# A change to a kernel

A Trainium2 kernel in raw Bass. Each change is traced through the code before it is run; then its result is given, and at the end why.

## The inputs

From the reference program:

~~~python
D_MODEL = 1024
BATCH = 1
SEQ = 1024
DEPTH = 1
DEC_BATCH = 8
DEC_SEQ = 4
PAST_LEN = 512
PAGE_SIZE = 128
H_M = 4
DK_M = 128
DV_M = 128
W_M = H_M * DV_M
H_F = 8
DH_F = 64
W_F = H_F * DH_F
D_FF = -(-8 * D_MODEL // (3 * 256)) * 256
PLE_DIM = 256
CHUNK = 128
Q_BLOCK = 128
EPS = 1e-6
F_SCALE = DH_F ** -0.5
K_SCALE_M = DK_M ** -0.5
SPLIT_SIZES = (W_M, W_M, W_M, W_M, H_M, H_M, W_F, W_F, W_F, H_F, D_MODEL, D_MODEL)
D_IN = sum(SPLIT_SIZES)
kernel_name = 'mlstm_fox_gated_hybrid_step'
_drawn_inputs = setup_inputs
def setup_inputs(seed: int = 0) -> dict:
    key = jax.random.key(seed)
    ks = iter(jax.random.split(key, 48))
    f32 = jnp.float32
    def nrm(shape, scale):
        return jax.random.normal(next(ks), shape, f32) * scale
    n_pages = PAST_LEN // PAGE_SIZE
    n_used = DEC_BATCH * n_pages
    n_pool = n_used + n_used // 4
    page_table = jax.random.permutation(next(ks), n_pool)[:n_used].reshape(DEC_BATCH, n_pages).astype(jnp.int32)
    return {
        'x_prompt': nrm((BATCH, SEQ, D_MODEL), 1.0),
        'x_sample': nrm((DEC_BATCH, DEC_SEQ, D_MODEL), 1.0),
        'p_prompt': nrm((DEPTH, BATCH, SEQ, PLE_DIM), 1.0),
        'p_sample': nrm((DEPTH, DEC_BATCH, DEC_SEQ, PLE_DIM), 1.0),
        'cache_k': nrm((DEPTH, n_pool, PAGE_SIZE, H_F, DH_F), 1.0),
        'cache_v': nrm((DEPTH, n_pool, PAGE_SIZE, H_F, DH_F), 1.0),
        'cache_logf': jax.nn.log_sigmoid(2.5 + nrm((DEPTH, n_pool, PAGE_SIZE, H_F), 1.0)),
        'state_C': nrm((DEPTH, DEC_BATCH, H_M, DK_M, DV_M), 0.1),
        'state_n': nrm((DEPTH, DEC_BATCH, H_M, DK_M), 0.1),
        'state_m': nrm((DEPTH, DEC_BATCH, H_M), 1.0),
        'page_table': page_table,
        'g_mix': 1.0 + nrm((DEPTH, D_MODEL), 0.02),
        'w_in': nrm((DEPTH, D_MODEL, D_IN), D_MODEL ** -0.5),
        'b_mi': nrm((DEPTH, H_M), 0.1),
        'b_mf': jnp.linspace(3.0, 6.0, H_M, dtype=f32)[None, :] + nrm((DEPTH, H_M), 0.1),
        'b_ff': jnp.linspace(1.0, 4.0, H_F, dtype=f32)[None, :] + nrm((DEPTH, H_F), 0.1),
        'g_mh': 1.0 + nrm((DEPTH, H_M, DV_M), 0.02),
        'g_qn': 1.0 + nrm((DEPTH, DH_F), 0.02),
        'g_kn': 1.0 + nrm((DEPTH, DH_F), 0.02),
        'w_pa': nrm((DEPTH, W_M, D_MODEL), W_M ** -0.5),
        'w_pb': nrm((DEPTH, W_F, D_MODEL), W_F ** -0.5),
        'w_out': nrm((DEPTH, D_MODEL, D_MODEL), D_MODEL ** -0.5),
        'g_ffn': 1.0 + nrm((DEPTH, D_MODEL), 0.02),
        'w_gu': nrm((DEPTH, D_MODEL, 2 * D_FF), D_MODEL ** -0.5),
        'w_down': nrm((DEPTH, D_FF, D_MODEL), D_FF ** -0.5),
        'g_ple': 1.0 + nrm((DEPTH, D_MODEL), 0.02),
        'w_ple_gate': nrm((DEPTH, D_MODEL, D_MODEL), D_MODEL ** -0.5),
        'w_ple_proj': nrm((DEPTH, PLE_DIM, D_MODEL), PLE_DIM ** -0.5),
    }
def setup_inputs(seed=0):
    import zlib
    import numpy as np
    out = dict(_drawn_inputs(seed))
    spreads = {}
    factors = {'g_mh': 8.0, 'g_qn': 8.0, 'g_kn': 2.798, 'g_ffn': 4.319, 'g_ple': 8.0}
    for name, (base, spread) in spreads.items():
        noise = np.random.default_rng([zlib.crc32(name.encode()), seed]).standard_normal(out[name].shape)
        drawn = base * np.exp(spread * noise) if base else spread * noise
        out[name] = jnp.asarray(drawn.astype(out[name].dtype))
    for name, factor in factors.items():
        out[name] = (out[name] * factor).astype(out[name].dtype)
    return out
~~~

## The kernel

This version passes the check below. Parts that the changes do not touch are left out, as marked.

~~~python
from contextlib import ExitStack
import concourse.bass as bass
from concourse import mybir
F32 = mybir.dt.float32
F32R = mybir.dt.float32r
BF16 = mybir.dt.bfloat16
I32 = mybir.dt.int32
ALU = mybir.AluOpType
ACT = mybir.ActivationFunctionType
AX = mybir.AxisListType
P = 128
D = 1024
KC = D // P
SEQ = 1024
DB, DS = 8, 4
NS = DB * DS
T = SEQ + NS
NT = 3
TW = T // NT
HT = T // 4
HM, DM = 4, 128
HF, DH = 8, 64
W = 512
NCH = SEQ // P
PAGES, PAGE = 4, 128
# ... lines 26 to 31 left out
GB = 4
# ... lines 33 to 35 left out
def program(nc, a, o):
    ctx = ExitStack()
    with ctx:
        def at(name, kb, shape, dt=F32):
            return nc.alloc_sbuf_tensor_at(name, shape, dt, offset=BASE + kb)
# ... lines 41 to 45 left out
        ROOM = 212800
        b01 = [ctx.enter_context(nc.psum_tensor(f"bank{i}", [P, 512], F32)) for i in range(2)]
        PAIR = [ctx.enter_context(nc.psum_tensor(f"pair{i}", [P, 1024], F32)) for i in range(3)]
        BANK = b01 + [PAIR[i][:, j * 512:(j + 1) * 512] for i in range(3) for j in range(2)]
# ... lines 50 to 176 left out
        XR = at("XR", ROOM - KC * T * 4, [P, KC, T])
# ... lines 178 to 198 left out
        raw, wha, wla, gs, after = [], [], [], [], []
# ... lines 200 to 206 left out
        t_base = top[0]
# ... lines 208 to 216 left out
        hst5 = at("hst5", t_base + (KC + HM) * T * 4, [P, HM, T])
# ... lines 218 to 221 left out
        rv = [at("rv0", rv_at, [P, TW]), at("rv1", rv_at + TW * 4, [P, TW]), take("rv2", [P, TW])]
        assert top[0] <= attn_consts_end, top[0]
        sqt = tmp
        rvB = at("rvB", attn_consts, [P, T])
        FSZ = 4 * HT * 2 * 4
        xfh, xfl = [], []
# ... lines 228 to 230 left out
        wfh = take("wfh", [P, 7, 4 * P], F32R)
        wfl = take("wfl", [P, 7, 4 * P], F32R)
# ... lines 233 to 235 left out
        t1_at = t_base - 2 * KC * P * 4 * 2 - 256 - 2 * FSZ
        assert s_end <= t1_at
        for f, where in enumerate((t_base, t_base + 2 * FSZ, t_base + 4 * FSZ, t_base + 6 * FSZ, t1_at, late, late + 2 * FSZ)):
            xfh.append(at(f"xfh{f}", where, [P, 4, 2 * HT], F32R))
            xfl.append(at(f"xfl{f}", where + FSZ, [P, 4, 2 * HT], F32R))
        t3x_at = t1_at + 2 * FSZ
        t3x = at("t3x", t3x_at, [P, 4, 2 * HT])
# ... lines 243 to 248 stand in the diff
        pTl = take("pTl", [P, 2, T], F32R)
        pjh = take("pjh", [P, 2, D], F32R)
# ... lines 251 to 256 left out
        s1 = at("s1", rv_at, [P, 2, HT])
        top[0] = attn_consts
        v6 = take("v6", [P, 2, HT])
        v7 = take("v7", [P, 2, HT])
        assert top[0] <= attn_consts_end
        top[0] = ROOM - KC * T * 4
        sg1 = take("sg1", [P, 2, HT])
        up1 = take("up1", [P, 2, HT])
        up2 = take("up2", [P, 2, HT])
        sg2 = take("sg2", [P, 2, HT])
        hst = [take(f"hst{j}", [P, 2, 2 * HT]) for j in range(2)]
        assert top[0] <= ROOM - KC * T * 2
        pjs = at("pjs", wf_end, [P, 3, TW])
        wdr, wdh, wdl, hbr, hbh, hbl = [], [], [], [], [], []
        for j, (where, h_where) in enumerate(((t3x_at, wf_end), (t1_at, t1_at + 3 * D * 4), (late, late + 3 * D * 4))):
            wdr.append(at(f"wdr{j}", where, [P, D]))
            wdh.append(at(f"wdh{j}", where + D * 4, [P, D], F32R))
# ... lines 274 to 298 left out
        def lg_bank(i):
            at = i % 2 * 512 if i < 4 else 0
            return pA[:, at:at + (i + 1) * P]
        def tp_bank(i):
            at = i % 2 * 512 if i < 4 else 0
# ... lines 304 to 381 left out
        qs_done = sem("qs_done")
# ... lines 383 to 386 left out
        u_mm = sem("u_mm")
# ... lines 388 to 468 left out
        rv_done = again("rv_done")
# ... lines 470 to 478 left out
        pj_outa = again("pj_outa")
        pj_st = [again(f"pj_st{i}") for i in range(3)]
        ra_ld = [again("ra_ld0"), again("ra_ld1")]
        ws_done = again("ws_done")
        wf_hi = again("wf_hi")
        wf_lo = again("wf_lo")
        xnorm = again("xnorm")
        t3_done = again("t3_done")
        t1_done = again("t1_done")
        t2_done = again("t2_done")
        t4_done = again("t4_done")
        xf_hi = again("xf_hi")
        xf_lo = [again(f"xf_lo{i}") for i in range(7)]
        p_mm = again("p_mm")
        s1_done = again("s1_done")
        ev_done = again("ev_done")
        g1_done = again("g1_done")
        sl2_done = again("sl2_done")
        h1_done = again("h1_done")
        h2_done = again("h2_done")
        hf_st = [again("hf_st0"), again("hf_st1")]
# ... lines 500 to 525 left out
        XTILES = NCH + 1
# ... lines 527 to 540 left out
        TAIL = (2, 2)
        IN3 = sum(sum(x) for x in FILL) + sum(TAIL)
# ... lines 543 to 568 stand in the diff
            if n % NFF == NFF - 1:
                eng.wait_ge(dn_mm, KC * (n // NFF + 1))
            else:
                eng.wait_ge(kd_mm, n + 1 - n // NFF)
        def bank_down(c):
            return BANK[(c + 6) % 8][:, 0:TW]
        def bank_gate(v):
            return BANK[(6, 7, 0, 1)[v % 4]][:, 0:TW]
        def bank_proj(u):
# ... lines 578 to 592 stand in the diff
            return range(FIRST + halves_before(g, i) // 6, FIRST + (halves_before(g, i) + FILL[g][i]) // 6)
        FILL_END = FIRST + halves_before(HF - 1, NCH) // 6, FIRST + IN3 // 6
        block = ctx.enter_context(nc.Block())
        @block.sync
        def _(sp):
# ... lines 598 to 606 left out
            def store_unit(u):
                i = u % XTILES
                rows = trows(i)
                sp.wait_ge(unit_out, u + 1)
                sp.dma_start(plane(u // XTILES)[i * P:i * P + rows, :], stage[0:rows, u % 3]).then_inc(unit_st[u % 3], 16)
# ... lines 612 to 690 left out
            def load_qk(g):
                if g:
                    sp.wait_ge(qk_lo, 2 * g)
                rows = slice(g * DH, (g + 1) * DH)
# ... lines 695 to 708 left out
            def load_pages(g, first, last):
                for n in range(first, last):
                    at_p = g * GB * PAGES + n
# ... lines 712 to 783 left out
            for c in range(2, KC):
# ... lines 785 to 791 left out
                if c >= 4:
                    k = 2 * (c - 4)
                    sp.dma_start(XR[:, k:k + 2, :], a["xT"].rearrange("(k p) t -> p k t", p=P)[:, k:k + 2, :]).then_inc(xr_in, 16)
# ... lines 795 to 804 left out
            def store_x(c):
                sp.wait_ge(x5_done, 3 * c + 6)
                sp.dma_start(o["xS"][c * P:(c + 1) * P, :], XR[:, c, :]).then_inc(xs_st, 16)
            def load_hidden(n):
                for j in range(2):
                    cols = slice(j * FF + n * P, j * FF + (n + 1) * P)
                    sp.dma_start(rawG[:] if n == 0 and j == 0 else rawA[n % 2][:, j], chunked("w_gu")[:, :, cols]).then_inc(ra_ld[n % 2], 16)
            def store_hidden(n):
                sp.wait_ge(h1_done, 2 * n + 2)
# ... lines 814 to 820 stand in the diff
                    sp.wait_ge(a_mm, 36)
                    sp.dma_start(pin[:], a["pT"].rearrange("(k p) t -> p k t", p=P)).then_inc(p_in, 16)
                    sp.dma_start(pjr[:], chunked("w_ple_proj")).then_inc(pj_in, 16)
                    sp.wait_ge(t_done, 30)
                    load_hidden(0)
# ... lines 826 to 828 left out
                store_x(c)
            for u in range(NT * KC):
# ... lines 831 to 849 stand in the diff
                sp.dma_start(wdr[j][:], a["w_down"][0][k * P:(k + 1) * P, :]).then_inc(wd_in[j], 16)
                if t == 0:
                    sp.wait_ge(hf_st[k % 2], 32 * (k // 2 + 1))
# ... lines 853 to 859 stand in the diff
            def load_proj(v):
                t, c = v // KC, v % KC
# ... lines 862 to 873 left out
            store_hidden(PAIRS - 2)
            load_down(1)
            load_down(2)
            store_hidden(PAIRS - 1)
            for n in range(3, STEPS):
                load_down(n)
                if n == 3:
                    for j in range(2):
                        sp.wait_ge(hf_st[j], 16 * PAIRS)
                    sp.wait_ge(xs_st, 16 * KC)
                    sp.dma_start(XR[:], o["xS"].rearrange("(k p) t -> p k t", p=P)).then_inc(xr2_in, 16)
# ... lines 885 to 900 left out
        def _(pool):
# ... lines 902 to 1014 left out
            for n in range(10):
                if n < 2:
                    pool.wait_ge(f_mm, 3 * (FIRST + CHUNKS - 1 + n))
                elif n < 6:
# ... lines 1019 to 1024 left out
                if n == 1:
                    pool.wait_ge(h5_in, 16)
                    for h in range(HM):
                        nc.gpsimd.tensor_tensor(rvm[:, h, :], hst5[:, h, :], hst5[:, h, :], ALU.mult).then_inc(hsq, 1)
# ... lines 1029 to 1033 left out
            def add_squares(n):
# ... lines 1035 to 1037 left out
                nc.gpsimd.tensor_tensor(rv[t][:], rv[t][:], sqt[:, t, :], ALU.add).then_inc(sum5, 1)
            for c in range(KC - 2):
                for t in range(NT):
                    add_squares(NT * c + t)
                pool.wait_ge(o_mm, NT * c + 9)
# ... lines 1043 to 1079 stand in the diff
                if c == 1:
                    if t == 2:
                        pool.wait_ge(ss7_mm, 1)
                    nc.gpsimd.tensor_tensor(sqs[:, t % 2, :], sqa[:, 0, :], sqa[:, 1, :], ALU.add).then_inc(sq7, 1)
                else:
                    pool.wait_ge(sq7, 7 * t + c - 1)
                    nc.gpsimd.tensor_tensor(sqs[:, t % 2, :], sqs[:, t % 2, :], sqa[:, c % 4, :], ALU.add).then_inc(sq7, 1)
            for n in range(STEPS):
                pool.wait_ge(wd_hi, n + 1)
                nc.gpsimd.tensor_tensor(wdl[n % 3][:], wdr[n % 3][:], wdh[n % 3][:].bitcast(F32), ALU.subtract).then_inc(wd_lo, 1)
                if n >= 8 and n % 4 == 0 and n < 40:
                    j = n // 4 - 2
                    pool.wait_ge(gw_hi, j + 1)
                    nc.gpsimd.tensor_tensor(gwl[:, j], gwr[j % 2][:], gwh[:, j].bitcast(F32), ALU.subtract).then_inc(gw_lo, 1)
                for t, first in ((0, NFF + 3), (1, 2 * NFF + 3)):
                    if first < n < first + KC:
                        add_square7(t, n - first)
# ... lines 1097 to 1100 left out
        def _(act):
# ... lines 1102 to 1126 left out
            def unit_evac(u):
                rows = trows(u % XTILES)
# ... lines 1129 to 1265 left out
            def high_qk(g, which):
# ... lines 1267 to 1269 left out
                dst, src = ((qst, qd), (khh, kd))[which]
# ... lines 1271 to 1290 left out
            for g in range(HF):
                for i in range(NCH):
# ... lines 1293 to 1299 left out
                    done = halves_before(g, i)
# ... lines 1301 to 1304 left out
            done = halves_before(HF - 1, NCH)
# ... lines 1306 to 1345 left out
            for n in range(HM * NT):
                h, t = n // NT, n % NT
                act.wait_ge(hss_mm, n + 1)
                nc.scalar.activation(rvm[:, h, t * TW:(t + 1) * TW], BANK[4 + n % 4][:, 0:TW], ACT.Ln, scale=1.0 / DM, bias=epsc[:]).then_inc(hln, 1)
# ... lines 1350 to 1355 left out
            for h in range(HM):
                act.wait_ge(hm_done, h + 1)
                nc.scalar.copy(acth[:, h, :], rvm[:, h, :]).then_inc(hm_hi, 1)
                if h < 3:
                    sigmoid5(5 + h)
            with act.Fori(0, 2) as g:
                for c in range(4):
                    act.wait_ge(g5_in[c % 2], g * 32 + 16 * (c // 2) + 80)
                    nc.scalar.activation(gs[c % 2][:], gs[c % 2][:], ACT.Sigmoid).then_inc(g5_sig, 1)
                    for t in range(NT):
                        act.wait_ge(t_done, g * 12 + 3 * c + t + 1 + 6)
                        act.sem_inc(spare, 1)
# ... lines 1368 to 1380 stand in the diff
                    for k in range(2):
                        nc.scalar.copy(pTh[:, k, :], pin[:, k, :]).then_inc(pt7_hi, 1)
                if c == 2:
                    act.wait_ge(pj_in, 16)
                    for k in range(2):
                        nc.scalar.copy(pjh[:, k, :], pjr[:, k, :]).then_inc(pj_hi, 1)
# ... lines 1387 to 1393 stand in the diff
                    act.wait_ge(sum5, 3 * c + t + 1)
                    nc.scalar.activation(sqt[:, t, :], XR[:, c, cut(t)], ACT.Square).then_inc(sq5, 1)
            for t in range(NT):
                act.wait_ge(ss5_mm, t + 1)
                nc.scalar.activation(rv[t][:], BANK[4 + t][:, 0:TW], ACT.Ln, scale=1.0 / D, bias=epsc[:]).then_inc(act_own, 1)
            for t in range(NT):
                act.wait_ge(act_own, 5 + t + 1)
                nc.scalar.activation(rvB[:, cut(t)], rv[t][:], ACT.Exp, scale=-0.5).then_inc(rv_done, 1)
            def proj_out(u):
# ... lines 1403 to 1440 stand in the diff
                for s in range(2):
                    act.wait_ge(ev_done, event(n, "c11", s))
                    nc.scalar.activation(sg1[:, s], sg1[:, s], ACT.Silu).then_inc(g1_done, 1)
                if more:
                    for f in range(2, 7):
                        high_weight(n + 1, f)
                for s in range(2):
                    act.wait_ge(ev_done, event(n, "g2", s))
                    nc.scalar.activation(sg2[:, s], sg2[:, s], ACT.Silu).then_inc(sl2_done, 1)
            def square7(t, c):
                act.wait_ge(x6_done, KC * t + c + 1)
                x = XR[:, c, cut(t)]
# ... lines 1453 to 1457 left out
            def rms7(t):
                act.wait_ge(ss7_mm, t + 1)
                nc.scalar.activation(rv7[:, t], BANK[2 + t // 2][:, 0:TW], ACT.Ln, scale=1.0 / D, bias=epsc[:]).then_inc(act_own, 1)
# ... lines 1461 to 1496 left out
        def _(dve):
# ... lines 1498 to 1723 left out
            def low_t(g, u):
# ... lines 1725 to 1729 left out
                nc.vector.tensor_tensor(tl[at_c].rearrange("p a t -> p (a t)"), tmp[:, t, :],
                                        th[at_c].rearrange("p a t -> p (a t)").bitcast(F32), ALU.subtract).then_inc(t_lo, 1)
            with dve.Fori(0, 2) as g:
                own.enter(g, 12)
                for u in range(12):
# ... lines 1735 to 1741 left out
                    own.step(nc.vector.tensor_tensor(tmp[:, t, :], BANK[u % 4][:, 0:TW], gs[c % 2][:, t * TW:(t + 1) * TW], ALU.mult))
                    nc.vector.tensor_tensor(tmp[:, t, :], tmp[:, t, :], tpart[:, bass.ds(g * 4 + c, 1), t * TW:(t + 1) * TW].rearrange("p a t -> p (a t)"),
                                            ALU.add).then_inc(t_done, 1)
# ... lines 1745 to 1747 left out
                own.leave(2)
            dve.wait_ge(xr_in, 64)
# ... lines 1750 to 1760 stand in the diff
                        dve.wait_ge(pt7_hi, k + 1)
                        nc.vector.tensor_tensor(pTl[:, k, :], pin[:, k, :], pTh[:, k, :].bitcast(F32), ALU.subtract).then_inc(pt7_lo, 1)
                if c == 3:
# ... lines 1764 to 1782 stand in the diff
                nc.vector.tensor_copy(pjs[:, u % 3, :], bank_proj(u)).then_inc(pj_outd, 1)
            dve.wait_ge(rv_done, NT)
            dve.wait_ge(xs_st, 16 * KC)
# ... lines 1786 to 1845 stand in the diff
                    dve.wait_ge(ev_done, event(n, "v7", s))
                    if n:
                        dve.wait_ge(h2_done, 2 * n - 1 + s)
                    nc.vector.tensor_tensor(up2[:, s], v7[:, s], bank_p(n, 4, s), ALU.add).then_inc(ev_done, 1)
                    nc.vector.tensor_tensor(v6[:, s], v6[:, s], bank_p(n, 4, s), ALU.add).then_inc(ev_done, 1)
                for s in range(2):
                    dve.wait_ge(p_mm, at_p + 10 + s)
                    if n:
                        dve.wait_ge(h1_done, 2 * n - 1 + s)
                    nc.vector.tensor_tensor(up1[:, s], v7[:, s], bank_p(n, 5, s), ALU.add).then_inc(ev_done, 1)
                if n >= 2:
                    dve.wait_ge(hf_st[n % 2], 32 * (n // 2))
                for s in range(2):
                    dve.wait_ge(g1_done, 2 * n + s + 1)
                    dve.wait_ge(ev_done, event(n, "u1", s))
                    nc.vector.tensor_tensor(hst[n % 2][:, 0, sub(s)], sg1[:, s], up1[:, s], ALU.mult).then_inc(h1_done, 1)
                for s in range(2):
                    dve.wait_ge(p_mm, at_p + 12 + s)
                    dve.wait_ge(ev_done, event(n, "w", s))
                    nc.vector.tensor_tensor(sg2[:, s], v6[:, s], bank_p(n, 6, s), ALU.add).then_inc(ev_done, 1)
            hidden2(PAIRS - 1)
# ... lines 1867 to 1910 left out
        def _(pe):
# ... lines 1912 to 1915 left out
            def unit(u, squares=0):
                q, i = u // XTILES, u % XTILES
                rows = trows(i)
# ... lines 1919 to 1956 left out
            for u in range(2 * XTILES, 3 * XTILES):
                if u == 2 * XTILES + 2:
                    pe.wait_ge(rows_done, 1)
                    for i in range(XTILES):
                        bank, c = (3, i) if i < 5 else (4, i - 5)
                        rows = trows(i)
# ... lines 1963 to 2143 left out
            def values4(g):
                pe.wait_ge(pt4_done, g + 1)
                nc.tensor.matmul(BANK[2 + g][:], pT4[0:NS, PAGES, :], v4[:], start=True, stop=False)
                for i in range(PAGES):
                    for b in range(GB):
                        rows = slice(b * NS, (b + 1) * NS)
# ... lines 2150 to 2220 left out
            with pe.Fori(0, KC // 2) as g:
                for u in range(6):
# ... lines 2223 to 2229 left out
                    product(BANK[u % 3][:, 0:TW], chunks8((wha, wla), j), [lambda k, b=b: b[:, k, t * TW:(t + 1) * TW] for b in (th, tl)],
                            range(KC)).then_inc(o_mm, 1)
            def sums5():
                pe.wait_ge(sum5, 3 * KC + 3)
                for t in range(NT):
                    nc.tensor.matmul(BANK[4 + t][:, 0:TW], ones[:], rv[t][:], start=True, stop=True).then_inc(ss5_mm, 1)
            pe.wait_ge(pt7_lo, 2)
            pe.wait_ge(pj_lo, 2)
            for u in range(NT * KC):
# ... lines 2239 to 2241 left out
                if u >= 4:
                    projected(pe, u - 4)
                product(bank_proj(u), [lambda k, b=b: b[:, k, c * P:(c + 1) * P] for b in (pjh, pjl)],
                        [lambda k, b=b: b[:, k, cut(t)] for b in (pTh, pTl)], range(2)).then_inc(pj_mm, 1)
                if u == 2:
# ... lines 2247 to 2277 stand in the diff
                t, k = n // NFF, n % NFF
                pe.wait_ge(wd_lo, n + 1)
                pe.wait_ge(hb_lo, n + 1)
                for c in range(KC):
                    if n == 0:
                        pe.wait_ge(ev_done, event(PAIRS - 1, ("w", "u1", "g2", "v7")[c // 2], c % 2))
                    elif k == 0 and t == 2 and c < 4:
                        pe.wait_ge(pgn, 5 + c)
                    elif k == 0 and t:
# ... lines 2287 to 2294 left out
            def gates7(t):
                pe.wait_ge(x6_done, KC * (2 if t else 1) + 5 + t // 2)
                pe.wait_ge(sq7, 7 * t + 7)
                nc.tensor.matmul(BANK[2 + t // 2][:, 0:TW], ones[:], sqs[:, t % 2, :], start=True, stop=True).then_inc(ss7_mm, 1)
# ... lines 2299 to 2323 left out
ROWS = ("rows", (3 * HM + HF, T))
def kernel(**inputs):
# ... lines 2326 to 2329 left out
    arrays, ins, outs = {}, {}, {}
# ... lines 2331 to 2341 left out
        ins[name] = nc.dram_tensor(f"in_{name}", x.shape, mybir.dt.from_np(x.dtype), kind="ExternalInput").ap()
    for name, shape in OUTS:
        outs[name] = nc.dram_tensor(f"out_{name}", shape, F32, kind="ExternalOutput").ap()
    for name, shape in SCRATCH:
        outs[name] = nc.dram_tensor(f"scratch_{name}", shape, F32, kind="Internal").ap()
    outs["rows"] = nc.dram_tensor("scratch_rows", ROWS[1], F32, kind="Internal").ap()
# ... lines 2348 to 2354 left out
~~~

## The check

Each version is built for the chip and then run in the instruction-level simulator with its race detector on. The run must end, and the outputs must be finite and agree with the reference within bounds. A version can fail by a data race, a semaphore race, a deadlock, NaN or inf, wrong values, a read of memory that it has not written, or a refusal by the build. The simulator fills memory that was never written with NaN and refuses most reads of bytes that still belong to an earlier tile. The race detector takes semaphore waits and drains, with what follows from them, as order. Queue order serves between TensorE's matmuls and transposes, except in the row-tile case below; on another engine it does not order a compute instruction's write after an earlier compute instruction's read, whatever the distance. It also counts as data races, when nothing orders them, two engines on one PSUM bank and 32-partition quadrant, reads included; two matmuls from different row tiles of one tiling mode into one bank and quadrant; and two Pool instructions in which different Q7 cores both read or both write the same 16 partitions, the cores being counted from each operand's start partition. A wait on an engine's compute instruction covers its earlier compute instructions. Most reads of SBUF or PSUM bytes last written under another tensor's name are refused, padding included.

## Change 1, to the kernel above

~~~diff
--- before.py
+++ after.py
@@ -243,6 +243,7 @@
         rawA = [at("rawA0", t_base - 2 * KC * P * 4, [P, 2, KC, P]), at("rawA1", t_base - 4 * KC * P * 4, [P, 2, KC, P])]
         assert t3x_at + FSZ <= t_base - 2 * KC * P * 4
         rawG = at("rawG", after[0], [P, KC, P])
+        hst0 = at("hst_first", t_base - 2 * KC * P * 4, [P, 2, 2 * HT])
         assert t_base - KC * P * 4 >= after[1]
         top[0] = late
         pTh = take("pTh", [P, 2, T], F32R)
@@ -543,26 +544,33 @@
         UNITS4 = 3 * CHUNKS - IN3 // 2
         assert IN3 % 6 == 0 and UNITS4 == 18
         PAIRS, STEPS = NFF, NT * NFF
-        HIGHS = [(f, i) for i in range(4) for f in (0, 2, 3)] + [(f, i) for f in (1, 4, 6, 5) for i in range(4)]
-        def half(k, h):
-            return XR[:, k, :].rearrange("p (t h i) -> p h t i", t=NT, h=2)[:, h]
+        HIGHS = [(x, m) for x in ("b11", "b21", "b12", "t3", "b22", "t2", "t4", "t1") for m in range(2)]
+        FORM = {"b11": 0, "t2": 1, "b21": 2, "t3": 3, "b12": 4, "t1": 4, "t4": 5, "b22": 6}
+        PJ_DVE = 5
+        def weights_before(n):
+            return 7 * n - 3 if n else 0
+        def products_before(n):
+            return 14 * n - 6 if n else 0
+        def x_form(x, m):
+            if x == "t3":
+                return t3x[:, 2 * m:2 * m + 2].rearrange("p k (t i) -> p k t i", t=NT)
+            first, h = {"b11": (0, 0), "t2": (0, 0), "b12": (0, 1), "t1": (0, 1), "b21": (4, 0), "t4": (4, 0), "b22": (4, 1)}[x]
+            return XR[:, first + 2 * m:first + 2 * m + 2, :].rearrange("p k (t h i) -> p h k t i", t=NT, h=2)[:, h]
+        def split_form(buf, x, m):
+            return buf[FORM[x]][:, 2 * m:2 * m + 2].rearrange("p k (t i) -> p k t i", t=NT)
         def thirds(x):
             return x.rearrange("p (t i) -> p t i", t=NT)
-        def b11(i):
-            return half(i, 0)
-        def b12(i):
-            return half(i, 1)
-        def b21(i):
-            return half(4 + i, 0)
-        def b22(i):
-            return half(4 + i, 1)
         def blocks_of(n):
             gate, up = rawA[n % 2][:, 0] if n else rawG, rawA[n % 2][:, 1]
             return gate[:, 0:4], gate[:, 4:], up[:, 0:4], up[:, 4:]
         def weight_form(n, f):
             a11, a12, a21, a22 = blocks_of(n)
+            if n == 0:
+                return (a11, a12, a21, a22)[f]
             s2, s3 = (sx[:, j].rearrange("p (k n) -> p k n", k=4) for j in range(2))
             return (a11, s2, a12, s3, a21, a22, a12)[f]
+        def weight_slot(n, f):
+            return f if n else 3 + f
         def sub(s):
             return slice(s * HT, (s + 1) * HT)
         def stepped(eng, n):
@@ -578,15 +586,17 @@
             return BANK[(3, 7, 0, 1)[u % 4]][:, 0:TW]
         def bank_p(n, f, s):
             return BANK[(14 * n + 2 * f + s) % 8][:, 0:HT]
+        def bank_first(h, up, s):
+            return BANK[(6 + 4 * h + 2 * up + s) % 8][:, 0:HT]
         EVENTS = [("v6", 0), ("v6", 1), ("c11", 0), ("c11", 1), ("v7", 0), ("v7", 1), ("u2", 0), ("w", 0), ("u2", 1), ("w", 1),
                   ("u1", 0), ("u1", 1), ("g2", 0), ("g2", 1)]
         def event(n, what, s):
-            return 14 * n + EVENTS.index((what, s)) + 1
+            return 14 * (n - 1) + EVENTS.index((what, s)) + 1
         def projected(eng, u):
-            if u < 8:
+            if u < PJ_DVE:
                 eng.wait_ge(pj_outd, u + 1)
             else:
-                eng.wait_ge(pj_outa, u - 7)
+                eng.wait_ge(pj_outa, u - PJ_DVE + 1)
         def halves_before(g, i):
             return sum(sum(x) for x in FILL[:g]) + sum(FILL[g][:i])
         def chunks_ended(g, i):
@@ -814,7 +824,7 @@
                 sp.wait_ge(h2_done, 2 * n + 2)
                 rows = o["hf"][n * P:(n + 1) * P, :].rearrange("p (t h i) -> p h t i", t=NT, h=2)
                 for h in range(2):
-                    sp.dma_start(rows[:, h], thirds(hst[n % 2][:, h])).then_inc(hf_st[n % 2], 16)
+                    sp.dma_start(rows[:, h], thirds((hst[n % 2] if n else hst0)[:, h])).then_inc(hf_st[n % 2], 16)
             for c in range(KC):
                 load_piece(8 + c, c % 2, chunked("w_out")[:, :, c * P:(c + 1) * P], KC)
                 if c == 1:
@@ -831,19 +841,22 @@
                 c, t = u // NT, u % NT
                 projected(sp, u)
                 sp.dma_start(o["pjT"][c * P:(c + 1) * P, cut(t)], pjs[:, u % 3, :]).then_inc(pj_st[u % 3], 16)
-            sp.wait_ge(t2_done, 4)
-            sp.wait_ge(xf_lo[3], 4)
+            sp.wait_ge(t2_done, 2)
+            sp.wait_ge(xf_lo[3], 2)
             load_hidden(1)
-            for n in range(2, PAIRS):
-                sp.wait_ge(wf_lo, 7 * (n - 1))
+            store_hidden(0)
+            sp.wait_ge(hf_st[0], 32)
+            load_hidden(2)
+            for n in range(3, PAIRS):
+                sp.wait_ge(wf_lo, weights_before(n - 1))
                 load_hidden(n)
                 store_hidden(n - 2)
             def load_down(n):
                 t, k, j = n // NFF, n % NFF, n % 3
                 if n == 0:
-                    sp.wait_ge(wf_lo, 7 * PAIRS)
+                    sp.wait_ge(wf_lo, weights_before(PAIRS))
                 elif n < 3:
-                    sp.wait_ge(p_mm, 14 * PAIRS - 6 + 2 * n)
+                    sp.wait_ge(p_mm, products_before(PAIRS) - 6 + 2 * n)
                 else:
                     sp.wait_ge(wd_lo, n - 2)
                     sp.wait_ge(hb_lo, n - 2)
@@ -853,7 +866,7 @@
                 sp.dma_start(hbr[j][:], o["hf"][k * P:(k + 1) * P, cut(t)]).then_inc(hb_in[j], 16)
             def load_gate7(j):
                 if j < 2:
-                    sp.wait_ge(p_mm, 14 * PAIRS)
+                    sp.wait_ge(p_mm, products_before(PAIRS))
                 else:
                     sp.wait_ge(gw_lo, j - 1)
                 sp.dma_start(gwr[j % 2][:].rearrange("p (k n) -> p k n", k=KC), chunked("w_ple_gate")[:, :, j * P:(j + 1) * P]).then_inc(gw_in[j % 2], 16)
@@ -1043,37 +1056,28 @@
                 split_piece(c + 10, c // 2 + 6, c % 2, wha[c % 2][:], wla[c % 2][:])
             for n in range(NT * (KC - 2), NT * KC):
                 add_squares(n)
-            def low_form(f, i, src):
-                pool.wait_ge(xf_hi, HIGHS.index((f, i)) + 1)
-                nc.gpsimd.tensor_tensor(thirds(xfl[f][:, i]), src(i), thirds(xfh[f][:, i]).bitcast(F32), ALU.subtract).then_inc(xf_lo[f], 1)
-            for i in range(4):
-                pool.wait_ge(t3_done, i + 1)
-                nc.gpsimd.tensor_tensor(b12(i), b12(i), b11(i), ALU.subtract).then_inc(t1_done, 1)
-                low_form(0, i, b11)
-            for i in range(4):
-                low_form(2, i, b21)
-            for i in range(4):
-                low_form(4, i, b12)
-            for i in range(4):
-                low_form(6, i, b22)
+            def low_weight(n, f):
+                pool.wait_ge(wf_hi, weights_before(n) + f + 1)
+                nc.gpsimd.tensor_tensor(wfl[:, f].rearrange("p (k n) -> p k n", k=4), weight_form(n, f),
+                                        wfh[:, f].rearrange("p (k n) -> p k n", k=4).bitcast(F32), ALU.subtract).then_inc(wf_lo, 1)
             for n in range(1, PAIRS):
                 a11, a12, a21, a22 = blocks_of(n)
+                sums = 4 * (n - 1)
                 pool.wait_ge(ra_ld[n % 2], 32 * (n // 2 + 1))
-                pool.wait_ge(wf_lo, 7 * n)
+                pool.wait_ge(wf_lo, weights_before(n))
                 if n == 1:
                     for j in range(3):
                         pool.wait_ge(pj_st[j], 16 * KC)
+                    low_weight(1, 0)
                 nc.gpsimd.tensor_tensor(weight_form(n, 3), a11, a21, ALU.subtract).then_inc(ws_done, 1)
-                pool.wait_ge(ws_done, 4 * n + 1)
+                pool.wait_ge(ws_done, sums + 1)
                 nc.gpsimd.tensor_tensor(a21, a21, a22, ALU.add).then_inc(ws_done, 1)
-                pool.wait_ge(ws_done, 4 * n + 2)
+                pool.wait_ge(ws_done, sums + 2)
                 nc.gpsimd.tensor_tensor(weight_form(n, 1), a21, a11, ALU.subtract).then_inc(ws_done, 1)
-                for f in range(7):
-                    pool.wait_ge(wf_hi, 7 * n + f + 1)
-                    nc.gpsimd.tensor_tensor(wfl[:, f].rearrange("p (k n) -> p k n", k=4), weight_form(n, f),
-                                            wfh[:, f].rearrange("p (k n) -> p k n", k=4).bitcast(F32), ALU.subtract).then_inc(wf_lo, 1)
+                for f in range(1 if n == 1 else 0, 7):
+                    low_weight(n, f)
                     if f == 2:
-                        pool.wait_ge(wf_lo, 7 * n + 3)
+                        pool.wait_ge(wf_lo, weights_before(n) + 3)
                         nc.gpsimd.tensor_tensor(a12, a12, weight_form(n, 1), ALU.subtract).then_inc(ws_done, 1)
             def add_square7(t, c):
                 pool.wait_ge(sqr7, KC * t + c + 1)
@@ -1368,13 +1372,15 @@
                         nc.scalar.copy(th[:, bass.ds(g * 4 + c, 1), t * TW:(t + 1) * TW].rearrange("p a t -> p (a t)"), tmp[:, t, :]).then_inc(t_hi, 1)
             def high_weight(n, f):
                 act.wait_ge(ra_ld[n % 2], 32 * (n // 2 + 1))
-                if f in (1, 3, 4):
-                    act.wait_ge(ws_done, 4 * n + 3)
-                if f == 6:
-                    act.wait_ge(ws_done, 4 * n + 4)
-                if n:
-                    act.wait_ge(p_mm, 14 * (n - 1) + 2 * f + 2)
-                nc.scalar.copy(wfh[:, f].rearrange("p (k n) -> p k n", k=4), weight_form(n, f)).then_inc(wf_hi, 1)
+                if n and f in (1, 3, 4):
+                    act.wait_ge(ws_done, 4 * n - 1)
+                if n and f == 6:
+                    act.wait_ge(ws_done, 4 * n)
+                if n == 1 and f >= 3:
+                    act.wait_ge(p_mm, 6 if f < 5 else 8)
+                if n > 1:
+                    act.wait_ge(p_mm, products_before(n - 1) + 2 * f + 2)
+                nc.scalar.copy(wfh[:, weight_slot(n, f)].rearrange("p (k n) -> p k n", k=4), weight_form(n, f)).then_inc(wf_hi, 1)
             for c in range(KC):
                 if c == 1:
                     act.wait_ge(p_in, 16)
@@ -1387,7 +1393,7 @@
                 if c == 4:
                     act.wait_ge(pt7_lo, 2)
                     act.wait_ge(pj_lo, 2)
-                for f in {4: (0, 1, 2), 5: (3, 4), 6: (5, 6)}.get(c, ()):
+                for f in {4: (0, 1), 5: (2,), 6: (3,)}.get(c, ()):
                     high_weight(0, f)
                 for t in range(NT):
                     act.wait_ge(x5_done, 3 * c + t + 4)
@@ -1403,38 +1409,56 @@
                 act.wait_ge(pj_mm, u + 1)
                 act.wait_ge(pj_st[u % 3], 16 * (u // 3))
                 nc.scalar.copy(pjs[:, u % 3, :], bank_proj(u)).then_inc(pj_outa, 1)
-            def high_form(f, i, src):
-                nc.scalar.copy(thirds(xfh[f][:, i]), src(i)).then_inc(xf_hi, 1)
-            for i in range(4):
-                for u in range(8 + 4 * i, 12 + 4 * i):
+            def high_form(x, m):
+                if x in ("b11", "b12"):
+                    act.wait_ge(xnorm, 2 * m + 2)
+                elif x in ("b21", "b22"):
+                    act.wait_ge(xnorm, 2 * m + 6)
+                elif x == "t3":
+                    act.wait_ge(t3_done, m + 1)
+                elif x == "t2":
+                    act.wait_ge(t2_done, m + 1)
+                elif x == "t4":
+                    act.wait_ge(t4_done, m + 1)
+                else:
+                    act.wait_ge(t1_done, m + 1)
+                    act.wait_ge(p_mm, 8)
+                nc.scalar.copy(split_form(xfh, x, m), x_form(x, m)).then_inc(xf_hi, 1)
+            def silu_first(h, out, done):
+                for s in range(2):
+                    act.wait_ge(p_mm, 4 * h + s + 1)
+                    nc.scalar.activation(out[:, s], bank_first(h, 0, s), ACT.Silu).then_inc(done, 1)
+            out = PJ_DVE
+            for count, (x, m) in zip((3, 3, 3, 3, 3, 4), HIGHS):
+                for u in range(out, out + count):
                     proj_out(u)
-                act.wait_ge(xnorm, 2 * i + 2)
-                high_form(0, i, b11)
-                high_form(2, i, b21)
-                act.wait_ge(t3_done, i + 1)
-                nc.scalar.copy(xfh[3][:, i], t3x[:, i]).then_inc(xf_hi, 1)
-            for i in range(4):
-                act.wait_ge(t2_done, i + 1)
-                high_form(1, i, b11)
-            def rest_of_forms():
-                for i in range(4):
-                    act.wait_ge(t1_done, i + 1)
-                    high_form(4, i, b12)
-                for i in range(4):
-                    high_form(6, i, b22)
-                for i in range(4):
-                    act.wait_ge(t4_done, i + 1)
-                    high_form(5, i, b21)
-            for n in range(PAIRS):
-                at_p = 14 * n + 1
+                out += count
+                high_form(x, m)
+            high_form("t3", 0)
+            high_form("t3", 1)
+            high_form("b22", 0)
+            high_form("b22", 1)
+            silu_first(0, v6, g1_done)
+            high_form("t2", 0)
+            high_form("t2", 1)
+            high_weight(1, 0)
+            high_form("t4", 0)
+            high_form("t4", 1)
+            silu_first(1, v7, sl2_done)
+            high_weight(1, 1)
+            high_weight(1, 2)
+            high_form("t1", 0)
+            high_form("t1", 1)
+            for f in range(3, 7):
+                high_weight(1, f)
+            for n in range(1, PAIRS):
+                at_p = products_before(n) + 1
                 more = n + 1 < PAIRS
                 for s in range(2):
                     act.wait_ge(p_mm, at_p + s)
-                    if n:
+                    if n > 1:
                         act.wait_ge(ev_done, event(n - 1, "c11", s))
                     nc.scalar.copy(s1[:, s], bank_p(n, 0, s)).then_inc(s1_done, 1)
-                if n == 0:
-                    rest_of_forms()
                 if more:
                     high_weight(n + 1, 0)
                     high_weight(n + 1, 1)
@@ -1750,11 +1774,9 @@
             def low_weights(forms):
                 for f in forms:
                     dve.wait_ge(wf_hi, f + 1)
-                    nc.vector.tensor_tensor(wfl[:, f].rearrange("p (k n) -> p k n", k=4), weight_form(0, f),
-                                            wfh[:, f].rearrange("p (k n) -> p k n", k=4).bitcast(F32), ALU.subtract).then_inc(wf_lo, 1)
-                    if f == 2:
-                        dve.wait_ge(wf_lo, 3)
-                        nc.vector.tensor_tensor(blocks_of(0)[1], blocks_of(0)[1], weight_form(0, 1), ALU.subtract).then_inc(ws_done, 1)
+                    at_f = weight_slot(0, f)
+                    nc.vector.tensor_tensor(wfl[:, at_f].rearrange("p (k n) -> p k n", k=4), weight_form(0, f),
+                                            wfh[:, at_f].rearrange("p (k n) -> p k n", k=4).bitcast(F32), ALU.subtract).then_inc(wf_lo, 1)
             for c in range(KC):
                 if c == 2:
                     for k in range(2):
@@ -1764,19 +1786,12 @@
                     for k in range(2):
                         dve.wait_ge(pj_hi, k + 1)
                         nc.vector.tensor_tensor(pjl[:, k, :], pjr[:, k, :], pjh[:, k, :].bitcast(F32), ALU.subtract).then_inc(pj_lo, 1)
-                    a11, a12, a21, a22 = blocks_of(0)
-                    dve.wait_ge(ra_ld[0], 32)
-                    nc.vector.tensor_tensor(weight_form(0, 3), a11, a21, ALU.subtract).then_inc(ws_done, 1)
-                    dve.wait_ge(ws_done, 1)
-                    nc.vector.tensor_tensor(a21, a21, a22, ALU.add).then_inc(ws_done, 1)
-                    dve.wait_ge(ws_done, 2)
-                    nc.vector.tensor_tensor(weight_form(0, 1), a21, a11, ALU.subtract).then_inc(ws_done, 1)
-                low_weights({5: (0, 1, 2), 6: (3, 4), 7: (5, 6)}.get(c, ()))
+                low_weights({5: (0, 1), 6: (2,), 7: (3,)}.get(c, ()))
                 for t in range(NT):
                     u = 3 * c + t
                     dve.wait_ge(o_mm, u + 7)
                     nc.vector.tensor_tensor(XR[:, c, cut(t)], XR[:, c, cut(t)], BANK[u % 3][:, 0:TW], ALU.add).then_inc(x5_done, 1)
-            for u in range(8):
+            for u in range(PJ_DVE):
                 dve.wait_ge(pj_mm, u + 1)
                 if u >= 3:
                     dve.wait_ge(pj_st[u % 3], 16 * (u // 3))
@@ -1786,60 +1801,79 @@
             def normed5(k):
                 nc.vector.scalar_tensor_tensor(out=XR[:, k, :], in0=XR[:, k, :], scalar=gv[:, HM + k:HM + k + 1], in1=rvB[:],
                                                op0=ALU.mult, op1=ALU.mult).then_inc(xnorm, 1)
-            def low_form(f, i, src):
-                dve.wait_ge(xf_hi, HIGHS.index((f, i)) + 1)
-                nc.vector.tensor_tensor(thirds(xfl[f][:, i]), src(i), thirds(xfh[f][:, i]).bitcast(F32), ALU.subtract).then_inc(xf_lo[f], 1)
-            def t3(i):
-                return thirds(t3x[:, i])
-            for i in range(4):
-                normed5(i)
-                normed5(4 + i)
-                dve.wait_ge(xnorm, 2 * i + 2)
-                nc.vector.tensor_tensor(t3(i), b22(i), b12(i), ALU.subtract).then_inc(t3_done, 1)
-            for i in range(4):
-                dve.wait_ge(t1_done, i + 1)
-                dve.wait_ge(xf_lo[0], i + 1)
-                nc.vector.tensor_tensor(b11(i), t3(i), b11(i), ALU.add).then_inc(t2_done, 1)
-            for i in range(4):
-                low_form(1, i, b11)
-            for i in range(4):
-                low_form(3, i, t3)
-            def forms_t4():
-                for i in range(4):
-                    dve.wait_ge(xf_lo[2], i + 1)
-                    nc.vector.tensor_tensor(b21(i), b21(i), b11(i), ALU.subtract).then_inc(t4_done, 1)
+            def low_form(x, m):
+                dve.wait_ge(xf_hi, HIGHS.index((x, m)) + 1)
+                nc.vector.tensor_tensor(split_form(xfl, x, m), x_form(x, m), split_form(xfh, x, m).bitcast(F32), ALU.subtract).then_inc(xf_lo[FORM[x]], 1)
+            def hidden_first(h, gate, gate_done, done):
+                for s in range(2):
+                    dve.wait_ge(p_mm, 4 * h + s + 3)
+                    dve.wait_ge(gate_done, s + 1)
+                    nc.vector.tensor_tensor(hst0[:, h, sub(s)], gate[:, s], bank_first(h, 1, s), ALU.mult).then_inc(done, 1)
+            for k in range(4):
+                normed5(k)
+            for m in range(2):
+                normed5(4 + m)
+                low_form("b11", m)
+            for m in range(2):
+                normed5(6 + m)
+            for x in ("b21", "b12"):
+                for m in range(2):
+                    low_form(x, m)
+            dve.wait_ge(xnorm, KC)
+            for m in range(2):
+                nc.vector.tensor_tensor(x_form("t3", m), x_form("b22", m), x_form("b12", m), ALU.subtract).then_inc(t3_done, 1)
+            for x in ("t3", "b22"):
+                for m in range(2):
+                    low_form(x, m)
+            for m in range(2):
+                dve.wait_ge(xf_lo[4], m + 1)
+                dve.wait_ge(t3_done, m + 1)
+                nc.vector.tensor_tensor(x_form("t1", m), x_form("b12", m), x_form("b11", m), ALU.subtract).then_inc(t1_done, 1)
+            for m in range(2):
+                dve.wait_ge(xf_lo[0], m + 1)
+                dve.wait_ge(t1_done, m + 1)
+                nc.vector.tensor_tensor(x_form("t2", m), x_form("t3", m), x_form("b11", m), ALU.add).then_inc(t2_done, 1)
+            for m in range(2):
+                low_form("t2", m)
+            hidden_first(0, v6, g1_done, h1_done)
+            for m in range(2):
+                dve.wait_ge(xf_lo[2], m + 1)
+                nc.vector.tensor_tensor(x_form("t4", m), x_form("b21", m), x_form("t2", m), ALU.subtract).then_inc(t4_done, 1)
+            for m in range(2):
+                low_form("t4", m)
+            hidden_first(1, v7, sl2_done, h2_done)
+            for m in range(2):
+                low_form("t1", m)
+            dve.wait_ge(xf_lo[4], 4)
+            dve.wait_ge(xf_lo[1], 2)
             def hidden2(n):
                 for s in range(2):
                     dve.wait_ge(sl2_done, 2 * n + s + 1)
                     nc.vector.tensor_tensor(hst[n % 2][:, 1, sub(s)], sg2[:, s], up2[:, s], ALU.mult).then_inc(h2_done, 1)
-            for n in range(PAIRS):
-                at_p = 14 * n + 1
-                if n:
+            for n in range(1, PAIRS):
+                at_p = products_before(n) + 1
+                if n > 1:
                     hidden2(n - 1)
                 for s in range(2):
                     dve.wait_ge(p_mm, at_p + 2 + s)
-                    dve.wait_ge(s1_done, 2 * n + s + 1)
-                    if n:
+                    dve.wait_ge(s1_done, 2 * n + s - 1)
+                    if n > 1:
                         dve.wait_ge(ev_done, event(n - 1, "g2", s))
+                    else:
+                        dve.wait_ge(h1_done, s + 1)
                     nc.vector.tensor_tensor(v6[:, s], s1[:, s], bank_p(n, 1, s), ALU.add).then_inc(ev_done, 1)
-                if n == 0:
-                    forms_t4()
-                    dve.wait_ge(t4_done, 4)
-                    dve.wait_ge(xf_lo[4], 4)
-                    dve.wait_ge(xf_lo[1], 4)
                 for s in range(2):
                     dve.wait_ge(p_mm, at_p + 4 + s)
                     if n:
                         dve.wait_ge(h1_done, 2 * n - 1 + s)
                     nc.vector.tensor_tensor(sg1[:, s], s1[:, s], bank_p(n, 2, s), ALU.add).then_inc(ev_done, 1)
-                if n == 0:
-                    for i in range(4):
-                        low_form(5, i, b21)
                 for s in range(2):
                     dve.wait_ge(p_mm, at_p + 6 + s)
                     dve.wait_ge(ev_done, event(n, "v6", s))
-                    if n:
+                    if n > 1:
                         dve.wait_ge(ev_done, event(n - 1, "u1", s))
+                    else:
+                        dve.wait_ge(h2_done, s + 1)
                     nc.vector.tensor_tensor(v7[:, s], v6[:, s], bank_p(n, 3, s), ALU.add).then_inc(ev_done, 1)
                 for s in range(2):
                     dve.wait_ge(p_mm, at_p + 8 + s)
@@ -2247,31 +2281,48 @@
                     sums5()
             def form_product(n, f, s):
                 q = 2 * f + s
-                if n == 0 and q < 8:
-                    if q < 4:
-                        projected(pe, NT * KC - (2, 1, 4, 4)[q])
-                    if q == 4:
-                        pe.wait_ge(rv_done, NT)
-                    if q == 7:
-                        projected(pe, NT * KC - 3)
+                if n == 1 and q < 8:
+                    pe.wait_ge((g1_done, h1_done, sl2_done, h2_done)[f], s + 1)
                 elif q < 8:
                     pe.wait_ge(ev_done, event(n - 1, ("v7", "w", "u1", "g2")[f], s))
                 elif q < 10:
-                    pe.wait_ge(s1_done, 2 * n + s + 1)
+                    pe.wait_ge(s1_done, 2 * n + s - 1)
                 else:
                     pe.wait_ge(ev_done, event(n, ("v6", "c11")[f - 5], s))
                 w, x = (wfh, wfl), (xfh, xfl)
                 out = bank_p(n, f, s)
                 for k in range(4):
-                    if n == 0 and s == 0:
-                        pe.wait_ge(xf_lo[f], k + 1)
+                    if n == 1 and s == 0 and k == 0:
+                        pe.wait_ge(xf_lo[f], 4 if f == 4 else 2)
                     for i, j in ((0, 0), (0, 1), (1, 0)):
                         ins = nc.tensor.matmul(out, w[i][:, f, k * P:(k + 1) * P], x[j][f][:, k, sub(s)],
                                                start=k == 0 and (i, j) == (0, 0), stop=k == 3 and (i, j) == (1, 0))
                 ins.then_inc(p_mm, 1)
-            for n in range(PAIRS):
+            def first_product(h, up, s):
+                q = 4 * h + 2 * up + s
+                if q == 0:
+                    pe.wait_ge(rv_done, NT)
+                if q in (1, 2, 3, 5):
+                    projected(pe, NT * KC - (0, 3, 2, 1, 0, 4)[q])
+                out = bank_first(h, up, s)
+                for j in range(2):
+                    x, slot = FORM[("b11", "b21", "b12", "b22")[2 * h + j]], 3 + 2 * up + j
+                    for k in range(4):
+                        if q % 4 == 0 and k % 2 == 0:
+                            pe.wait_ge(xf_lo[x], k // 2 + 1)
+                        if h == 0 and s == 0 and k == 0:
+                            pe.wait_ge(wf_lo, 2 * up + j + 1)
+                        for a, b in ((wfh, xfh), (wfh, xfl), (wfl, xfh)):
+                            ins = nc.tensor.matmul(out, a[:, slot, k * P:(k + 1) * P], b[x][:, k, sub(s)],
+                                                   start=(j, k) == (0, 0) and (a, b) == (wfh, xfh), stop=(j, k) == (1, 3) and a is wfl)
+                ins.then_inc(p_mm, 1)
+            for h in range(2):
+                for up in range(2):
+                    for s in range(2):
+                        first_product(h, up, s)
+            for n in range(1, PAIRS):
                 for f in range(7):
-                    pe.wait_ge(wf_lo, 7 * n + f + 1)
+                    pe.wait_ge(wf_lo, weights_before(n) + f + 1)
                     for s in range(2):
                         form_product(n, f, s)
             def down(n):
~~~

### Trace

1. The hunks in diff order:
   - `hst0` is a new SBUF tensor, named `hst_first`, at `t_base - 8192`.
   - The helpers are rewritten: `HIGHS`, `FORM`, `x_form`, `weight_slot`, `bank_first`, `event`, and `projected` with `PJ_DVE = 5`.
   - SP stores pair 0 from `hst0`, loads pair 2 after `hf_st[0]`, and shifts its counts.
   - Pool drops its x forms and the pair-0 sums.
   - ACT takes four pair-0 weights in slots 3..6, a new form order, and `silu_first`.
   - DVE takes all the low forms, t1..t4 and `hidden_first`.
   - PE gets `first_product` (8 products) and a pair loop from 1.

2. Arithmetic of pair 0. `blocks_of(0)` gives gate k 0..3, gate k 4..7, up k 0..3 and up k 4..7, in slots 3, 4, 5 and 6. PE uses `slot = 3 + 2*up + j` with x forms b11, b21 for h=0 and b12, b22 for h=1, so this is the plain gate and up product over k=0..7. `start` holds only at (j,k)=(0,0) on the high-high term, and `stop` at (1,3) on `wfl`. The formulas t3 = b22-b12, t1 = b12-b11, t2 = t3+b11 and t4 = b21-t2 keep the old meaning, and slots 1, 3, 4, 5 still receive t2, t3, t1, t4.

3. Bytes of `hst0`. HT=264, so the size is 2*528*4 = 4224 and the span is t_base-8192 to t_base-3968. `rawA0` starts at the same byte, and its up half starts at t_base-4096, so 128 bytes of the live pair-0 up block are covered. Do these clash? They are written only in `hidden_first(1, ..)`, s=1. That DVE wait on `p_mm` 8 follows PE's wait on `wf_lo` 4, which follows the ACT and DVE reads of the up block. `load_hidden(2)` rewrites all of `rawA0` only after `hf_st[0]` reaches 32, which is both stores. The overlap is ordered, and no read of `rawA0` meets the `hst_first` name.

4. PSUM banks. `bank_first` gives 6,7,0,1,2,3,4,5 for q=0..7. The last projections u=20..23 use banks 3,7,0,1. `projected` is awaited for 21 at q=1 (bank 7), 22 at q=2 (bank 0), 23 at q=3 (bank 1) and 20 at q=5 (bank 3). Banks 4, 5, 6 held the square sums, closed by `rv_done` 3 at q=0. Bank 2 held out-projection results read by DVE before the low forms that PE awaits. Pair 1 uses (14+q)%8, the same order, and waits on `g1_done`, `h1_done`, `sl2_done`, `h2_done` for q<8. Each names the reader of that very bank.

5. Projection counts. DVE copies u=0..4; ACT copies 3+3+3+3+3+4 = 19, u=5..23. `pj_outa` for u is u-4. PE at u=9 awaits `pj_outa` 0+... corrected: `projected(pe, 5)` needs `pj_outa` 1, which is ACT's first copy. ACT's u=5 needs `pj_st[2]` 16 from the store of u=2, a DVE copy. No cycle.

6. Form order. ACT issues b11, b21, b12, t3, b22, t2, t4, t1, each m=0,1, which equals `HIGHS`. `xnorm` order is chunks 0..3, 4, 5, 6, 7; b11 waits 2 and 4, b21 waits 6 and 8, matching the chunks read. DVE's t3 awaits `xnorm` 8 for its own writes.

7. In-place updates. Could t1 overwrite b12 while it is read? It awaits `xf_lo[4]` m+1 (ACT's read lies before that) and `t3_done` m+1. t2 over b11 awaits `xf_lo[0]` and `t1_done`, the latter covering t1's read of b11. t4 over b21 awaits `xf_lo[2]`; its read of t2 follows `low_form("t2")`, whose `xf_hi` follows ACT's `t2_done` wait. All ordered.

8. Slot 4 is shared by b12 and t1. ACT's t1 copy awaits `p_mm` 8, after all first products, and `t1_done`, after DVE's low read of the b12 high part. DVE's low t1 follows that `xf_hi`. Pair 1 awaits `xf_lo[4]` 4. No early pass, since the third increment needs `p_mm` 8. Slot 6 lies at `late`, beside the projection operands; ACT writes b22 only after copying u=23, so PE has finished reading them.

9. `v6` and `v7` cover `rvB`. `silu_first(0, ..)` awaits `p_mm` 1, which follows `xf_lo[2]` 2, issued after all eight `normed5`. `sg1`, `up1`, `up2`, `sg2` and `hst` cover XR chunks 0..3; DVE waits `xf_lo[4]` 4 and `xf_lo[1]` 2 first, and the t4 reads of t2 are closed by the `xf_hi` of t4.

10. Weight counts. `weights_before` is 0, 4, 11; `wf_hi` and `wf_lo` gain 4 from pair 0, then 7 each. `wf_lo` changes hands from DVE to Pool behind Pool's wait for 4. `ws_done` is 3 and 4 for pair 1, 7 and 8 for pair 2, matching `4*n-1` and `4*n`. ACT refills slots 3 and 4 after `p_mm` 6 (the last gate product is q=5), and 5 and 6 after 8. SP's load 3 awaits `wf_lo` 11, the end of pair 1 in the same buffer.

11. Is there a cycle in the first stretch? ACT's `high_weight(1, 0)` needs `ra_ld[1]` 32. SP needs `t2_done` 2 and `xf_lo[3]` 2, and DVE reaches both once ACT has issued t3 and b12. `high_weight(1, 1)` needs `ws_done` 3; Pool needs `wf_hi` 5, just given, and `pj_st`. `hidden_first(1, ..)` needs `sl2_done`, issued before that weight. The chain moves forward.

12. Middle and last pairs. `p_mm` before pair n is 14n-6: 8 at n=1, so `at_p` is 9. `event` starts at 1 for pair 1, and `s1_done` is 2n+s-1. `hf_st[0]` is 32 from pair 0, so the n=2 and n=4 waits of 32 and 64 hold. With NFF=22 each semaphore ends at 352 = 16*PAIRS.

13. Operands. `x_form` has k, t and i in the free dims, but k stride 1056 equals 3*352, so k and t form one regular step of 352. DVE's `hidden_first` has one PSUM input, as the Trainium skill requires. The earlier tenants of the `wfh` slots at ACT's c=4 stand in left-out lines; the retained `pt7_lo` and `pj_lo` waits precede these writes.

14. The riskiest new access is the `hst0` write over live `rawA0` bytes, closed by `p_mm` behind `wf_lo`. The counts and waits agree throughout, so a pass is forecast, with small doubt over the unprinted layout.

Verdict before the run: it passes the check (chance of passing: 82 in 100).

### Result

The version passed the check. It also gave the right result on a Trainium2 chip.

## Why change 1 passed

A near version failed with a data race:

~~~text
RaceCondition: Single-core race (core 0)
WRITE(xfh6_194) without proper synchronization with prior op READ(pjh_203) which is PE instruction #5480, but this WRITE is only synchronized with PE instructions through #5472.
Prior Instruction I-15062 :  PE Matmult out=[dt.float32@bank1_set:[[512, 128], [1, 352]]] in=[dt.float32r@pTl_202_set+704:[[2112, 128], [1, 352]], dt.float32r@pjh_203_set+896:[[2048, 128], [1, 128]]] start_tensor_calc=False stop_tensor_calc=False tile_size=(128, 128) tile_position=(0, 0) 
[cut]
~~~

From that version to this one:

~~~diff
--- before.py
+++ after.py
@@ -545,5 +545,5 @@
         assert IN3 % 6 == 0 and UNITS4 == 18
         PAIRS, STEPS = NFF, NT * NFF
-        HIGHS = [(x, m) for x in ("b11", "b21", "b12", "b22", "t3", "t2", "t4", "t1") for m in range(2)]
+        HIGHS = [(x, m) for x in ("b11", "b21", "b12", "t3", "b22", "t2", "t4", "t1") for m in range(2)]
         FORM = {"b11": 0, "t2": 1, "b21": 2, "t3": 3, "b12": 4, "t1": 4, "t4": 5, "b22": 6}
         PJ_DVE = 5
@@ -1430,5 +1430,5 @@
                     nc.scalar.activation(out[:, s], bank_first(h, 0, s), ACT.Silu).then_inc(done, 1)
             out = PJ_DVE
-            for count, (x, m) in zip((3, 3, 3, 2, 2, 2, 2, 2), HIGHS):
+            for count, (x, m) in zip((3, 3, 3, 3, 3, 4), HIGHS):
                 for u in range(out, out + count):
                     proj_out(u)
@@ -1437,4 +1437,6 @@
             high_form("t3", 0)
             high_form("t3", 1)
+            high_form("b22", 0)
+            high_form("b22", 1)
             silu_first(0, v6, g1_done)
             high_form("t2", 0)
@@ -1815,5 +1817,5 @@
             for m in range(2):
                 normed5(6 + m)
-            for x in ("b21", "b12", "b22"):
+            for x in ("b21", "b12"):
                 for m in range(2):
                     low_form(x, m)
@@ -1821,6 +1823,7 @@
             for m in range(2):
                 nc.vector.tensor_tensor(x_form("t3", m), x_form("b22", m), x_form("b12", m), ALU.subtract).then_inc(t3_done, 1)
-            for m in range(2):
-                low_form("t3", m)
+            for x in ("t3", "b22"):
+                for m in range(2):
+                    low_form(x, m)
             for m in range(2):
                 dve.wait_ge(xf_lo[4], m + 1)
~~~

The easiest place to break is slot 6. `xfh` index 6 starts at `late + 2 * FSZ`, with `xfl` index 6 one FSZ later, and FSZ is 4 * 264 * 2 * 4 = 8448 bytes. `pTh` and `pTl` take 8448 bytes each from `late`, so `pjh` starts on the same byte as `xfh6`. ACT may write b22 there only after the last projection's matmuls have finished.

`proj_out` waits `pj_mm` u + 1, and a wait on a PE compute instruction covers its earlier compute instructions. With counts (3, 3, 3, 3, 3, 4) ACT does 19 copies, u=5..23, before `high_form("b12", 1)`; t3 and b22 come later. `pj_mm` 24 therefore lies before the b22 write.

The near version put b22 seventh in the zip with counts (3, 3, 3, 2, 2, 2, 2, 2). Only 17 copies, u=5..21, stood before `high_form("b22", 0)`, so ACT had waited for `pj_mm` 22 only. The message agrees: the unordered read is of `pjh` at +896 = 7 * 128 with `pTl` at +704 = 2 * 352 into bank1, which is u=23. If a projection is six matmuls (two chunks by three split products; the body of `product` is not printed), #5480, eight past #5472, lies, in the second projection after u=21.

The rule, that a write must be ordered after another engine's earlier read of the same bytes, is from the check and the message.

The trace in hindsight. Step 8 decided it: b22 is written only after u=23 has been copied.

False there: "Slot 6 lies at `late`, beside the projection operands". Slot 5 lies at `late`; slot 6 is at `late + 2 * FSZ`, on the bytes of `pjh`.

Step 1, "Pool drops its x forms and the pair-0 sums": the removed pair-0 sums were DVE's.

Step 11, "once ACT has issued t3 and b12": `low_form("b22", m)` precedes t1 and t2 on DVE, so ACT's b22 copies are needed too; ACT issues them next, so no cycle.

Step 14 named `hst0` the riskiest; the near run points to slot 6. Step 13 rested on left-out lines for the earlier tenants of `wfh`; the pass settles that doubt in the simulator, and the chip result was right.

To carry over. When a change reorders copies into buffers placed by hand over another phase's operands, compute the shared bytes and count which of that phase's last reads the writing engine has waited for before its first write.
